# A change to a kernel

A Trainium2 kernel in raw Bass. Each change is traced through the code before it is run; then its result is given, and at the end why.

## The inputs

From the reference program:

~~~python
D_MODEL = 1024
BATCH = 1
SEQ = 512
DEPTH = 1
CHUNK = 64
Q_BLOCK = 128
HEAD_DIM = 64
N_DIFF_HEADS = 4
N_SB_HEADS = 8
DIFF_WIDTH = N_DIFF_HEADS * 2 * HEAD_DIM
SB_WIDTH = N_SB_HEADS * HEAD_DIM
MIX_WIDTH = DIFF_WIDTH + SB_WIDTH
IN_WIDTH = 3 * MIX_WIDTH
D_FF = 4 * D_MODEL
ROPE_THETA = 10000.0
NORM_EPS = 1e-6
N_MOD = 6
DEPTH_2 = 2
N_MIXERS = 2
EXPAND = 2
D_INNER = EXPAND * D_MODEL
CONV_WIDTH = 31
CONV_IN_PROJ = 3 * D_INNER
RET_HEADS = 4
RET_QK_DIM = D_MODEL // RET_HEADS
RET_V_DIM = D_INNER // RET_HEADS
RET_IN_PROJ = 2 * RET_HEADS * RET_QK_DIM + 2 * D_INNER
CHUNK_2 = 128
ROPE_BASE = 10000.0
EPS = 1e-6
N_CONV_LAYERS = (DEPTH_2 + 1) // 2
N_RET_LAYERS = DEPTH_2 // 2
_first_inputs = second_inputs
_narrow_inputs = second_inputs
M_HEADS = 8
M_DQK = 64
M_DV = 128
M_QK = M_HEADS * M_DQK
M_V = M_HEADS * M_DV
M_CONV = 4
S_HEADDIM = 64
S_INNER = D_MODEL
S_HEADS = S_INNER // S_HEADDIM
S_GROUPS = 4
S_STATE = 128
S_CONV = 4
D_FF_3 = 2752
FFN_CONV = 3
def setup_inputs(seed=0):
    out = dict(first_inputs(seed))
    for name, value in second_inputs(seed + 1).items():
        if name != "x":
            out[name + "_2"] = value
    for name, value in third_inputs(seed + 2).items():
        if name != "x":
            out[name + "_3"] = value
    return out
def setup_inputs(seed=0):
    import zlib
    import numpy as np
    out = dict(_drawn_inputs(seed))
    spreads = {}
    factors = {'mix_norm_g': 3.235, 'lambda_q1': 5.858, 'lambda_k2': 8.0, 'diff_subln_g': 4.43}
    for name, (base, spread) in spreads.items():
        noise = np.random.default_rng([zlib.crc32(name.encode()), seed]).standard_normal(out[name].shape)
        drawn = base * np.exp(spread * noise) if base else spread * noise
        out[name] = __import__('jax').numpy.asarray(drawn.astype(out[name].dtype))
    for name, factor in factors.items():
        out[name] = (out[name] * factor).astype(out[name].dtype)
    return out
~~~

## The kernel

This version passes the check below. Parts that the changes do not touch are left out, as marked.

~~~python
import math
from contextlib import ExitStack, contextmanager
import concourse.bass as bass
import numpy as np
from concourse import mybir
F32 = mybir.dt.float32
F32R = mybir.dt.float32r
I32 = mybir.dt.int32
ALU = mybir.AluOpType
ACT = mybir.ActivationFunctionType
AX_X = mybir.AxisListType.X
ds = bass.ds
P = 128
S = 512
# ... lines 15 to 17 left out
TW = 256
# ... lines 19 to 23 left out
CONV_K = 31
# ... lines 25 to 82 left out
def col(st, name, c, rows=P):
# ... lines 84 to 86 left out
def sems(nc, ctx, prefix, names):
    taken = {s.num for s in FINISHED}
    made = []
    for n in names.split():
        s = ctx.enter_context(nc.semaphore(f"{prefix}_{n}"))
        while s.num in taken:
            s = ctx.enter_context(nc.semaphore(f"{prefix}_{n}_instead_of_{s.num}"))
        made.append(s)
    CURRENT.extend(made)
    SEMS_OF.setdefault(id(ctx), []).extend(made)
    return made
class Part:
    def __init__(self, ctx):
        self.ctx, self.programs, self.inner = ctx, {}, []
# ... lines 101 to 110 left out
def meeting(nc, name):
    ctx = ExitStack()
    met, = sems(nc, ctx, name, "met")
# ... lines 114 to 142 left out
        before = meeting(nc, f"{name}{n}")
# ... lines 144 to 165 left out
def load_parts(nc, st, t):
    ctx = ExitStack()
    (cleared, const_in, rows_in, x_in, turned, params_out, xt_turned, x_out,
     lam_done, c_in, c_act, squares_in, first_rows_in) = sems(
# ... lines 170 to 174 left out
    moves, r, st.col0 = [], 0, {}
# ... lines 176 to 178 left out
        st.col0[name] = r
# ... lines 180 to 222 left out
    def _(act):
# ... lines 224 to 233 left out
        for c in range(KC):
            act.wait_ge(xt_turned, c + 1)
            act.activation(st.X[:, c, :], st.PS[:, c % 4, :], ACT.Copy).then_inc(x_out, 1)
# ... lines 237 to 263 left out
    def _(pe):
# ... lines 265 to 273 left out
        pe.transpose(st.PS[:, 7, 0:P], rows[:, 0, :], st.ident).then_inc(turned, 1)
    @part.vector
    def _(dve):
        for e, c in st.eps.items():
            ins = dve.memset(c, e)
        ins.then_inc(params_out, 1)
# ... lines 280 to 287 left out
    def _(act):
        act.wait_ge(turned, 2)
        act.activation(st.params[:, P:5 * P], st.PS[:, 4, :], ACT.Copy)
        act.activation(st.params[:, 5 * P:n_rows], st.PS[:, 5, 0:tail_rows], ACT.Copy).then_inc(params_out, 1)
# ... lines 292 to 308 left out
def modulation_parts(nc, st, t, c_act, first_turned, norm_sum):
    ctx = ExitStack()
# ... lines 311 to 313 left out
    landed = sems(nc, ctx, "ada", " ".join(f"landed{s}" for s in range(N)))
    free = sems(nc, ctx, "ada", " ".join(f"free{s}" for s in range(N)))
    asked, added, by_pe, later_added, later_summed = sems(
# ... lines 317 to 321 left out
    sums = st.A[:, 24:24 + len(by_dve), :].rearrange("p c (h n) -> p (c h) n", h=2)
# ... lines 323 to 434 left out
def norm_part(nc, st, name, src, width, eps, gain, shift=None, out=None, split=None, centre=False,
              silu=False, times=None, tmp=None, scratch=None, src_ready=None, banks=(4, 5), banks_free=None):
    ctx = ExitStack()
    n = len(src)
    squared, added, rstd_in, scaled = sems(nc, ctx, name, "squared added rstd scaled")
    total, centred = sems(nc, ctx, name, "total centred") if centre else [None, None]
    silued, timed = sems(nc, ctx, name, "silued timed") if silu else [None] * 2
    hi_in, lo_in = sems(nc, ctx, name, "hi lo") if split else [None, None]
# ... lines 443 to 465 left out
    def _(act):
# ... lines 467 to 479 left out
        def hi(c):
            if times:
                act.wait_ge(timed, c + 1)
            if shift and not silu and not out:
                act.activation(split[0][c], y[c], ACT.Identity, bias=shift[c]).then_inc(hi_in, 1)
            else:
                act.activation(split[0][c], y[c], ACT.Copy).then_inc(hi_in, 1)
        LAG = 3 if silu else 0
        for c in range(n + LAG):
            if c < n and (silu or split or shift_after):
                act.wait_ge(scaled, c + 1)
                if silu:
                    act.activation(y[c], y[c], ACT.Silu, bias=shift[c]).then_inc(silued, 1)
# ... lines 493 to 523 left out
def first_norm_parts(nc, st, src, eps, gain, shift, hi, lo, tmp, scratch, eps_in):
    ctx = ExitStack()
    squared, added, rstd_in, scaled, hi_in, lo_in = sems(nc, ctx, "n1", "squared added rstd scaled hi lo")
    sums, apply = Part(ctx), Part(ExitStack())
# ... lines 528 to 544 left out
    def _(act):
        for c in range(KC):
            act.wait_ge(scaled, c + 1)
            act.activation(hi[c], tmp[c], ACT.Identity, bias=shift[c]).then_inc(hi_in, 1)
# ... lines 549 to 562 left out
class EarlyNorm:
    def __init__(self, nc, st, name, src_seg, eps, gain, split, shift=None, inner=None, scratch=19):
        self.nc, self.st, self.src, self.eps, self.gain, self.split = nc, st, src_seg, eps, gain, split
        self.shift, self.inner = shift, inner
        self.ctx = ExitStack()
        (self.raw_hi, self.raw_lo, self.squared, self.added, self.total, self.rstd_in, self.made, self.hi_in,
         self.lo_in) = sems(
# ... lines 570 to 572 left out
        if inner:
            self.mixed, self.gained, self.rescaled = sems(nc, self.ctx, name, "mixed gained rescaled")
# ... lines 575 to 582 left out
        self.sums = [st.PS[:, 6 + k, :] for k in range(n)]
        self.rstd = st.PS[:, 6, :]
        self.scales = [1.0] if not inner else [None, 1.0]
        src_seg.after = self.after_tile
# ... lines 587 to 597 left out
    def scalar(self, act):
        st, X = self.st, self.st.X
        def squares(c):
# ... lines 601 to 605 left out
            for k, out in enumerate(self.halves_of_squares(c)):
                ins = act.activation(out, X[:, c, :], ACT.Square,
                                     scale=self.inner[0][c] if self.inner and k == 0 else D ** -0.5)
            ins.then_inc(self.squared, 1)
        def raw(c):
            act.activation(self.RH[c], X[:, c, :], ACT.Copy, scale=self.gain[c]).then_inc(self.raw_hi, 1)
# ... lines 612 to 631 left out
        for c in range(8):
            act.wait_ge(self.made, c + 1)
            y = st.PS[:, 4 + c % 2, :]
            if self.shift:
                act.activation(self.split[0][c], y, ACT.Identity, bias=self.shift[c]).then_inc(self.hi_in, 1)
            else:
                act.activation(self.split[0][c], y, ACT.Copy).then_inc(self.hi_in, 1)
        for c in range(8 * bool(self.inner)):
            act.activation(X[:, c, :], X[:, c, :], ACT.Copy, scale=self.inner[3][c]).then_inc(self.gained, 1)
# ... lines 641 to 644 left out
    def after_tile(self, dve, i, p):
        for c in (4 * i + 2 * p, 4 * i + 2 * p + 1):
# ... lines 647 to 649 left out
            if c:
                dve.wait_ge(self.squared, c + 1)
                dve.drain()
                for a, q in zip(self.acc, self.halves_of_squares(c)):
                    ins = dve.tensor_tensor(a, q, a, ALU.add)
                ins.then_inc(self.added, 1)
    def vector(self, dve):
        st, X = self.st, self.st.X
# ... lines 658 to 660 left out
        if self.inner:
# ... lines 662 to 664 left out
            dve.tensor_scalar(self.acc[1], self.sums[1], e, None, ALU.add).then_inc(self.mixed, 1)
# ... lines 666 to 699 left out
        st = self.st
# ... lines 701 to 715 left out
class CentredNorm:
    def __init__(self, nc, st, name, src_seg, eps, gain, bias, split=None, pre=None, scratch=None):
        self.st, self.src, self.gain, self.bias, self.split, self.pre = st, src_seg, gain, bias, split, pre
        self.eps = eps * pre[1] if pre else eps
        self.ctx = ExitStack()
        self.added, self.total, self.centred, self.squared, self.summed, self.rstd_in, self.scaled, self.hi_in, \
            self.lo_in = sems(nc, self.ctx, name, "added total centred squared summed rstd scaled hi lo")
        if pre:
            self.gained, = sems(nc, self.ctx, name, "gained")
            self.weight = eps ** 0.5
        scratch = st.spare if scratch is None else scratch
        spare = lambda k: scratch[:, k, :]
        self.acc, self.mean, self.rstd = spare(0), spare(1), spare(2)
        self.sq = [spare(3 + k) for k in range(4)]
        self.own = [spare(7), spare(9), spare(8), spare(9), spare(8), spare(9), spare(10), spare(11)]
        self.TOTAL, self.SUMSQ = st.PS[:, 4, :], st.PS[:, 5, :]
        src_seg.after = self.after_tile
# ... lines 733 to 738 left out
    def after_tile(self, dve, i, p):
        X = self.st.X
# ... lines 741 to 749 left out
    def tensor(self, pe):
# ... lines 751 to 757 left out
        if self.pre:
            for n, k in enumerate((0, 6, 7)):
                pe.matmul(self.SUMSQ, ones, self.own[k], start=(n == 0), stop=False)
        for c in range(KC):
            pe.wait_ge(self.squared, c + 1)
            pe.matmul(self.SUMSQ, ones, self.sq[c % 4], start=(c == 0 and not self.pre),
                      stop=(c == KC - 1)).then_inc(self.summed, 1)
    def scalar(self, act):
        st, X = self.st, self.st.X
# ... lines 767 to 769 left out
        for c in range(KC if self.pre else 0):
# ... lines 771 to 775 left out
            act.activation(X[:, c, :], X[:, c, :], ACT.Copy, scale=self.pre[0][c]).then_inc(self.gained, 1)
        for c in range(KC):
            act.wait_ge(self.centred, c + 1)
            if c >= 4:
                act.wait_ge(self.summed, c - 3)
            act.activation(self.sq[c % 4], X[:, c, :], ACT.Square).then_inc(self.squared, 1)
        act.wait_ge(self.summed, KC)
        act.activation(self.sq[0], self.SUMSQ, ACT.Ln, bias=st.eps_col(self.eps), scale=1.0 / D)
        act.drain()
        act.activation(self.rstd, self.sq[0], ACT.Exp, scale=-0.5).then_inc(self.rstd_in, 1)
        if not self.split:
            for c in range(KC):
                act.wait_ge(self.scaled, c + 1)
                act.activation(X[:, c, :], X[:, c, :], ACT.Identity, bias=self.bias[c]).then_inc(self.hi_in, 1)
            return
        for c in range(KC):
            act.wait_ge(self.scaled, c + 1)
            act.activation(self.split[0][c], X[:, c, :], ACT.Identity, bias=self.bias[c]).then_inc(self.hi_in, 1)
        for c in range(KC):
            act.wait_ge(self.lo_in, c + 1)
            act.activation(X[:, c, :], X[:, c, :], ACT.Identity, bias=self.bias[c])
    def vector(self, dve):
        X = self.st.X
# ... lines 799 to 805 left out
        def low(c):
            dve.wait_ge(self.hi_in, c + 1)
            dve.scalar_tensor_tensor(self.split[1][c], X[:, c, :], self.bias[c], self.split[0][c].bitcast(F32),
# ... lines 809 to 819 left out
def split_part(nc, st, name, src, hi, lo):
    ctx = ExitStack()
    made, hi_in, lo_in = sems(nc, ctx, name, "made hi lo")
# ... lines 823 to 825 left out
    def _(act):
        act.wait_ge(made, 1)
        for c in range(len(src)):
            act.activation(hi[c], src[c], ACT.Copy).then_inc(hi_in, 1)
# ... lines 830 to 833 left out
            dve.wait_ge(hi_in, c + 1)
            dve.tensor_tensor(lo[c], src[c], hi[c].bitcast(F32), ALU.subtract).then_inc(lo_in, 1)
    return part
class Phase:
    def __init__(self, col0, act=None, dve=None, order=None, takes=None, more=None, act_more=None, halves=None):
        self.col0, self.act, self.dve, self.more, self.act_more = col0, act, dve, more, act_more
        self.halves = halves
        self.order = order or ("act+dve" if act and dve else "act" if act else "dve")
        self.takes = takes
        self.stages = self.order in ("act+dve", "dve+act", "gate")
class Seg:
    def __init__(self, w, rhs, rounds, phases, stride=2 * TW, mode="features", row0=0, rows=D, width=TW, ready=None, pieces=None):
# ... lines 846 to 852 stand in the diff
                ph.takes = p
    def loads(self):
        return len(self.pieces) if self.pieces else 1 + (self.rows % P > 0)
    def posted_at(self, i, p):
        at = [q for q, ph in enumerate(self.phases) if ph.dve]
        return i * len(at) + (self.post0 + at.index(p) + 1)
    def staged_at(self, i, p):
        at = [q for q, ph in enumerate(self.phases) if ph.stages]
        return i * len(at) + (self.stage0 + at.index(p) + 1)
    def made_at(self, i, p):
        at = [q for q, ph in enumerate(self.phases) if ph.halves]
        return i * len(at) + (self.made0 + at.index(p) + 1)
    def result_ready(self, chunk):
        if self.made_by is not None:
            return self.posted, self.posted_at(chunk // 2, self.made_by)
        return self.posted, self.posted_at(chunk // 4, chunk // 2 % 2)
# ... lines 869 to 872 left out
    def all_ready(self, _):
        return self.posted, self.posted_at(self.rounds - 1, max(q for q, ph in enumerate(self.phases) if ph.dve))
# ... lines 875 to 881 left out
def seg_tiles(eng, seg, peel=False):
    q = len(seg.phases)
    if seg.after:
        for j in range(seg.rounds * q):
            yield seg.base + j, (seg.base + j) // 2, (seg.base + j) % 2, j // q, j % q
        return
    peel = peel or seg.early is not None
    if seg.rounds > 1:
        assert q % 2 == 0
        for p in range(q * peel):
            yield seg.base + p, (seg.base + p) // 2, (seg.base + p) % 2, 0, p
        with eng.Fori(int(peel), seg.rounds) as i:
            for p in range(q):
                yield i * q + (seg.base + p), i * (q // 2) + (seg.base + p) // 2, (seg.base + p) % 2, i, p
    else:
        for p in range(q):
            t = seg.base + p
            yield t, t // 2, t % 2, 0, p
def weights_sems(nc, name):
    ctx = ExitStack()
    return ctx, sems(nc, ctx, name, "landed0 landed1 acc_free0 acc_free1 split_done multiplied staged posted "
                                    "taken asked made rounded")
def weights_part(st, ctx, weight_sems, steps):
    landed, freed = weight_sems[0:2], weight_sems[2:4]
    split_done, multiplied, staged, posted, taken, asked, made, rounded = weight_sems[4:]
    base = stage0 = post = made0 = 0
    landings = [0, 0]
    for g in steps:
        if isinstance(g, Part):
            continue
        g.base, g.stage0, g.post0, g.posted, g.staged = base, stage0, post, posted, staged
# ... lines 913 to 927 left out
        before = sum((g.base + q) % 2 == slot for q in range(p))
# ... lines 929 to 939 left out
    def among_products(pe, g, j, ks):
# ... lines 941 to 949 left out
        for k in ks:
            for b, m in blocks:
                for n, (w, x) in enumerate(((wh, hi), (wh, lo), (wl, hi))):
# ... lines 953 to 956 left out
    def among_take(act, g, j):
# ... lines 958 to 961 left out
        ins = ph.act(act, acc_of(0), i, p)
        ins.then_inc(staged if ph.stages else freed[slot], 1)
        if ph.stages:
            act.drain().then_inc(freed[slot], 1)
    for g in steps:
        if not isinstance(g, Part) and g.among:
            g.products = lambda pe, j, ks, g=g: among_products(pe, g, j, ks)
# ... lines 969 to 972 left out
    def _(sp):
        def seg(g):
            full, rem = divmod(g.rows, P)
            body = g.w[g.row0:g.row0 + full * P, :].rearrange("(k p) n -> p k n", p=P)
            for t, turn, slot, i, p in seg_tiles(sp, g):
# ... lines 978 to 989 left out
                if g.beside_load:
                    g.beside_load(sp, i, p)
        run(steps, "sync", sp, seg)
    @part.vector
    def _(dve):
        def seg(g):
            if not any(ph.dve for ph in g.phases):
                if g.early:
                    dve.wait_ge(multiplied, g.base + SLOTS + 1)
                    g.early.take(dve, acc_of(g.base % 2))
                return
            for t, turn, slot, i, p in seg_tiles(dve, g):
                ph = g.phases[p]
                early = g.early is not None and isinstance(t, int) and t == g.base
                acc = acc_of(slot)
                if early:
                    dve.wait_ge(multiplied, t + SLOTS + 1)
                    acc = g.early.take(dve, acc)
# ... lines 1008 to 1012 left out
                ins = ph.dve(dve, acc, i, p)
                if ph.halves:
                    ins.then_inc(made, 1)
                    hi, lo = (h[:, ds(i * 4 + 2 * p, 2), :] for h in ph.halves)
                    dve.wait_ge(rounded, g.made_at(i, p))
                    ins = dve.tensor_tensor(lo, st.stage[:, p, :, :], hi.bitcast(F32), ALU.subtract)
                ins.then_inc(posted, 1)
# ... lines 1020 to 1022 left out
                if g.after:
                    g.after(dve, i, p)
        run(steps, "vector", dve, seg)
    @part.gpsimd
    def _(pool):
        pool.nop().then_inc(split_done, SLOTS)
        def seg(g):
            full, rem = divmod(g.rows, P)
            parts = [(P, slice(0, full))] + ([(rem, slice(full, full + 1))] if rem else [])
            for t, turn, slot, i, p in seg_tiles(pool, g, peel=g.beside is not None):
# ... lines 1033 to 1039 left out
                for rows, k0, k1 in [(P, k, min(k + 2, full)) for k in range(0, full, 2)] + \
                        ([(rem, full, full + 1)] if rem else []):
                    k = slice(k0, k1)
                    ins = pool.tensor_tensor(st.Wl[0:rows, slot, k, 0:g.width],
                                             st.raw_slot(slot)[0:rows, k, 0:g.width],
                                             st.Wh[0:rows, slot, k, 0:g.width].bitcast(F32), ALU.subtract)
                ins.then_inc(split_done, 1)
                if g.beside:
                    g.beside(pool, i, p)
            if g.beside:
                g.beside(pool, g.rounds, 0)
        run(steps, "gpsimd", pool, seg)
    @part.tensor
    def _(pe):
        pe.nop().then_inc(multiplied, SLOTS)
        def seg(g):
            parts = kparts(g)
            for t, turn, slot, i, p in seg_tiles(pe, g):
                pe.wait_ge(split_done, t + SLOTS + 1)
                pe.wait_ge(freed[slot], turn + 1)
                acc = acc_of(slot)
                early = g.early if g.early is not None and isinstance(t, int) and t == g.base else None
                hi, lo = g.rhs
                wh, wl = st.Wh[:, slot], st.Wl[:, slot]
                if early:
                    early.tensor_shift(pe, wh, wl)
                blocks = [(b, min(P, g.width - b * P)) for b in range(2) if g.width > b * P] \
                    if g.mode != "tokens" else [(b, TW) for b in range(NB)]
                if g.mode == "tokens":
                    order = [(k, rows, b, m) for b, m in blocks for k, rows in parts]
# ... lines 1070 to 1075 stand in the diff
                        pe.wait_ge(early.raw_lo, k + 1)
                    elif g.ready and b == 0:
                        pe.wait_ge(*g.ready(k))
                    for n, (w, x) in enumerate(((wh, hi), (wh, lo), (wl, hi))):
                        if g.mode == "tokens":
                            out = acc[:, b // 2, (b % 2) * TW:(b % 2) * TW + TW]
                            lhs, rhs = x[0:rows, k, b * P:(b + 1) * P], w[0:rows, k, 0:TW]
                        else:
                            out = acc[0:m, b, :]
                            lhs, rhs = w[0:rows, k, b * P:b * P + m], x[0:rows, k, :]
                            if early:
                                rhs = (early.RH if x is hi else early.RL)[k]
                        mm = pe.matmul(out, lhs, rhs, start=(k == parts[0][0] and n == 0),
                                       stop=(k == parts[-1][0] and n == 2))
                mm.then_inc(multiplied, 1)
        run(steps, "tensor", pe, seg)
    @part.scalar
    def _(act):
        for s in range(SLOTS):
            act.nop().then_inc(freed[s], 1)
        def round_stage(g, ph, i, p):
            act.wait_ge(made, g.made_at(i, p))
            act.activation(ph.halves[0][:, ds(i * 4 + 2 * p, 2), :], st.stage[:, p, :, :],
                           ACT.Copy).then_inc(rounded, 1)
        def seg(g):
            if not any(ph.act or ph.halves for ph in g.phases):
                return
            for t, turn, slot, i, p in seg_tiles(act, g):
# ... lines 1104 to 1110 left out
                if ph.order == "dve+act":
                    act.wait_ge(posted, g.posted_at(i, p))
# ... lines 1113 to 1115 left out
                if g.early is not None and isinstance(t, int) and t == g.base:
                    act.wait_ge(g.early.made, g.early.first_made)
                    acc = g.early.first
                ins = ph.act(act, acc, i, p)
                ins.then_inc(staged if ph.stages else freed[slot], 1)
# ... lines 1121 to 1126 left out
        run(steps, "scalar", act, seg)
    return part
def to_chunks(st, c0, func=ACT.Copy, scale=1.0, step=4):
# ... lines 1130 to 1132 left out
def to_tokens(view):
    def act(e, acc, i, p):
        return e.activation(view[:, :, ds(i * (2 * TW) + p * TW, TW)],
                            acc.rearrange("p b (h n) -> p (b h) n", h=2), ACT.Copy)
# ... lines 1137 to 1145 left out
def add_to_x(st, gate=None, x_scale=1.0):
    def dve(e, acc, i, p):
        for b in range(2):
            x = st.X[:, ds(i * 4 + (2 * p + b), 1), :]
            a = acc[:, b:b + 1, :]
            if gate is not None:
                ins = e.scalar_tensor_tensor(x, a, gate[:, ds(i * 4 + (2 * p + b), 1)], x, ALU.mult, ALU.add)
            else:
                ins = e.scalar_tensor_tensor(x, x, x_scale, a, ALU.mult, ALU.add)
        return ins
# ... lines 1156 to 1158 left out
def rope_parts(nc, st, t, tables_free, groups=((0, 4, 1), (5, 2, 6), (3, 7))):
    ctx = ExitStack()
    tables_in, rotated, by_sin, done = sems(nc, ctx, "rope", "tables_in rotated by_sin done")
    cos, sin = st.spare[:, 0, :], st.spare[:, 1, :]
# ... lines 1163 to 1165 left out
    SINED = lambda c: st.spare[:, 2 + ORDER.index(c) % 3, :]
    tables = Part(ctx)
    @tables.sync
    def _(sp):
        sp.wait_ge(*tables_free)
        sp.dma_start(st.spare[:, 0:2, :], t["rope"]).then_inc(tables_in, 16)
# ... lines 1172 to 1193 left out
def attention_part(nc, st, rope_done, hi, lo):
    ctx = ExitStack()
    (scored, maxed, exped, weighted, turned, wt_copied, summed, squared, ss_in, rstd_in, head_out) = sems(
        nc, ctx, "diff", "scored maxed exped weighted turned wt_copied summed squared ss rstd head_out")
    z_in, logged, sp_in, joined, suffixed, a_in, pv_done, pair_out, opened, hi_in, lo_in = sems(
        nc, ctx, "stick", "z logged softplus joined suffixed a pv pair_out opened hi lo")
    later_of, first_of = (lambda h: 2 * h + 1), (lambda h: 2 * h + 2)
    DH, SH, scale = DIFF_W // P, 8, 64 ** -0.5
# ... lines 1202 to 1204 left out
    SQ, LN, RSTD = st.A[:, 30, :], st.spare[:, 0, :], st.A[:, 31, :]
# ... lines 1206 to 1224 left out
    def _(pe):
# ... lines 1226 to 1245 left out
        def weigh(n):
# ... lines 1247 to 1253 left out
            if qb == NB - 1:
                mm.then_inc(summed, 1)
# ... lines 1256 to 1332 left out
    def _(act):
# ... lines 1334 to 1359 left out
        def copy_pair(c):
            act.wait_ge(pv_done, 2 * c + 2)
            act.activation(st.A[:, 12 + c, :], S_OUT, ACT.Copy).then_inc(pair_out, 1)
# ... lines 1363 to 1371 left out
        def copy_wt(n):
            act.wait_ge(turned, n + 1)
            w = (n % NB + 1) * P
            act.activation(WT(n)[:, 0:w], TURNED[:, 0:w], ACT.Copy).then_inc(wt_copied, 1)
        def head_square(h):
            act.wait_ge(summed, h + 1)
# ... lines 1378 to 1387 left out
        def high(c):
            if c < DH:
                act.wait_ge(head_out, c + 1)
            act.activation(hi[c], RESULT[c], ACT.Copy).then_inc(hi_in, 1)
# ... lines 1392 to 1496 left out
def rotary_parts(nc, st, t, memory_free, chunk_ready):
    ctx = ExitStack()
    pos_in, angled, sine = sems(nc, ctx, "rotary", "pos angled sine")
    R = lambda n: st.spare[:, n, :]
# ... lines 1501 to 1504 left out
    def _(sp):
        sp.wait_ge(*memory_free)
        sp.dma_start(posi, t["positions_2"].to_broadcast([P, S])).then_inc(pos_in, 16)
# ... lines 1508 to 1511 left out
        act.activation(half_sin, ang, ACT.Sin, scale=0.5).then_inc(sine, 1)
# ... lines 1513 to 1546 left out
def retention_part(nc, st, t):
    ctx = ExitStack()
    decay_in, scored, decayed, pv_done, copied, squared, added, ss_in, rstd_in, normed = sems(
        nc, ctx, "ret", "decay scored decayed pv copied squared added ss rstd normed")
    Dm = lambda h: st.spare[:, h, :]
    W = lambda h, b: st.spare[:, 4 + 4 * (h % 2) + b, :]
    SUM = lambda h: st.spare[:, 12 + h % 2, :]
    SQ = lambda h, e: st.spare[:, 14 + (3 * h + e) % 2, :] if e else SUM(h)
    O = lambda h, e: st.A[:, (2 * h, 2 * h + 1, 8 + 2 * h, 9 + 2 * h)[e], :]
    part, release = Part(ctx), Part(ExitStack())
    @part.sync
    def _(sp):
        sp.dma_start(st.spare[:, 0:4, :], t["decay"]).then_inc(decay_in, 16)
# ... lines 1560 to 1593 left out
    def _(act):
# ... lines 1595 to 1600 left out
        for h in range(RET_HEADS):
            if h >= 2:
                act.wait_ge(normed, 4 * (h - 1))
            for e in range(4):
# ... lines 1605 to 1608 left out
                act.activation(O(h, e), st.PS[:, 2 + e, :], ACT.Copy).then_inc(copied, 1)
# ... lines 1610 to 1613 left out
    def _(dve):
        dve.wait_ge(decay_in, 16)
        def decay(h, b):
# ... lines 1617 to 1620 left out
            dve.tensor_tensor(W(h, b)[:, 0:S - b * P], st.PS[:, n % 2, 0:S - b * P],
                              Dm(h)[:, 0:S - b * P], ALU.mult).then_inc(decayed, 1)
# ... lines 1623 to 1658 left out
def gates_parts(nc, st, rows_ready):
    ctx = ExitStack()
    biased, logged, scanned, turned, m_ready, floor_in = sems(nc, ctx, "gates", "biased logged scanned turned m floor")
# ... lines 1662 to 1695 left out
    def _(act):
# ... lines 1697 to 1700 left out
        act.activation(t1, t1, ACT.Exp, scale=-1.0)
        act.drain()
        act.activation(t1, t1, ACT.Ln, bias=1.0).then_inc(logged, 1)
        act.wait_ge(m_ready, 1)
        act.activation(floor, t2, ACT.Exp, scale=-1.0).then_inc(floor_in, 1)
# ... lines 1706 to 1715 left out
def mlstm_part(nc, st, beside, rows_beside):
    ctx = ExitStack()
    (scored, spread, exped, weighted, pv_done, kept, squared, measured, rstd_in, scaled, turned, head_out) = sems(
        nc, ctx, "ml", "scored spread exped weighted pv kept squared measured rstd scaled turned head_out")
    V = heads_with_one(st)
    W = lambda h, b: st.spare[:, 4 + 8 * (h % 2) + b, :]
    O = lambda h: st.A[:, 17 + h, :]
    negM = st.Bh[:, 0:2, :]
    SQ = lambda h, q: st.A[:, 25 + 2 * (h % 2), q * P:(q + 1) * P]
    table = lambda k: st.A[:, 26, 32 * k:32 * k + 32]
    SS, T, LN, R, FLOOR = (table(k) for k in range(5))
# ... lines 1727 to 1794 left out
    def _(act):
        def squares(h):
# ... lines 1797 to 1799 left out
            for q in range(NB):
                ins = act.activation(SQ(h, q), O(h)[:, q * P:(q + 1) * P], ACT.Square,
                                     accum_out=SS[:, NB * h + q:NB * h + q + 1])
            ins.then_inc(squared, 1)
# ... lines 1804 to 1813 left out
        for h in range(M_HEADS):
            for b in range(NB):
# ... lines 1816 to 1818 left out
                act.activation(W(h, b)[:, at(b)], SPREAD(h)[:, at(b)], ACT.Exp,
                               bias=st.cols[:, 16 * b + h:16 * b + h + 1]).then_inc(exped, 1)
# ... lines 1821 to 1838 left out
    def _(dve):
# ... lines 1840 to 1853 left out
        def scale(h):
            dve.wait_ge(rstd_in, h // GROUP + 1)
            for q in range(NB):
                o = O(h)[:, q * P:(q + 1) * P]
                ins = dve.tensor_scalar(o, o, R[:, NB * h + q:NB * h + q + 1], None, ALU.mult)
            ins.then_inc(scaled, 1)
# ... lines 1860 to 1892 left out
def steps_parts(nc, st, rows_ready):
    ctx = ExitStack()
    biased, logged, rate_in, dt_in, summed, ended, decayed, turned, free, cols_in = sems(
# ... lines 1896 to 1902 left out
    def _(dve):
# ... lines 1904 to 1919 left out
        dve.drain().then_inc(summed, 1)
        for b in range(NB):
            ins = dve.tensor_scalar(left[:, b * P:(b + 1) * P], total[:, b * P:(b + 1) * P],
                                    total[:, b * P + P - 1:b * P + P], -1.0, ALU.subtract, ALU.mult)
        ins.then_inc(ended, 1)
# ... lines 1925 to 1935 left out
    def _(act):
# ... lines 1937 to 1942 left out
        act.activation(t1, t1, ACT.Exp, scale=-1.0)
        act.drain()
        act.activation(t1, t1, ACT.Ln, bias=1.0).then_inc(logged, 1)
        act.wait_ge(summed, 1)
# ... lines 1947 to 1951 left out
    def _(pe):
        pe.wait_ge(dt_in, 1)
        pe.wait_ge(summed, 1)
# ... lines 1955 to 1961 left out
def mamba_inputs_part(nc, st, name, first, x_ready, banks_free):
    ctx = ExitStack()
    turned, scaled = sems(nc, ctx, name, "turned scaled")
# ... lines 1965 to 1985 left out
def mamba_parts(nc, st, b_ready, x_done):
    ctx = ExitStack()
    (bt_in, bt_kept, end_in, dec_in, cb_in, kept, xd_in, s_in, state_in, spread, exped, weighted, pv_done, crossed,
     joined, turned, out_in) = sems(
# ... lines 1990 to 1995 left out
    W = lambda h: (st.spare[:, 4, :], st.spare[:, 5, :], st.spare[:, 15, :], st.extra[:, 0, :])[h % 4]
# ... lines 1997 to 1999 left out
    R = S_HEADS // S_GROUPS
# ... lines 2001 to 2030 left out
    def _(act):
        for b in range(NC):
            act.wait_ge(bt_in, b + 1)
            act.activation(BT[b], st.PS[:, 4 + b, :], ACT.Copy).then_inc(bt_kept, 1)
        act.wait_ge(end_in, 1)
        act.activation(st.spare[:, 9, 192:256], st.PS[:, 7, 0:64], ACT.Copy).then_inc(dec_in, 1)
# ... lines 2037 to 2113 left out
    def _(act):
        act.wait_ge(s_in, 1)
        act.activation(STATE[0], S_NEW, ACT.Copy).then_inc(state_in, 1)
        for h in range(S_HEADS):
# ... lines 2118 to 2120 left out
            for q in range(NB):
                ins = act.activation(W(h)[:, q * P:(q + 1) * P], st.PS[:, h % 2, q * P:(q + 1) * P], ACT.Exp,
                                     bias=st.cols[:, 16 * q + h:16 * q + h + 1])
            ins.then_inc(exped, 1)
# ... lines 2125 to 2179 left out
def group_norm_parts(nc, st, src, gain, hi, lo, src_ready):
    ctx = ExitStack()
    squared, ss_in, rstd_in, scaled, hi_in, done = sems(nc, ctx, "gn", "squared ss rstd scaled hi done")
    SQ = lambda c: st.spare[:, 8 + c, :]
# ... lines 2184 to 2197 left out
    def _(act):
        act.preload_act_table_set(EXP_AND_LOG)
        for g in range(S_GROUPS):
            act.wait_ge(ss_in, g + 1)
            act.activation(SQ(2 * g), st.PS[:, 4 + g, :], ACT.Ln, bias=st.eps_col(1e-6), scale=1.0 / (2 * P))
            act.drain()
            act.activation(SQ(2 * g), SQ(2 * g), ACT.Exp, scale=-0.5).then_inc(rstd_in, 1)
        for c in range(8):
            act.wait_ge(scaled, c + 1)
            act.activation(hi[c], src[c], ACT.Copy).then_inc(hi_in, 1)
# ... lines 2208 to 2219 left out
def store_part(nc, st, out, chunk_done):
    ctx = ExitStack()
    turned, half_copied, vector_copied, scalar_copied, stored = sems(
# ... lines 2223 to 2227 left out
    def _(pe):
        for c in range(KC):
            pe.wait_ge(*chunk_done(c))
            for b in range(NB):
                mm = pe.transpose(st.PS[:, 2 * b + c // 4, (c % 4) * P:(c % 4 + 1) * P],
                                  st.X[:, c, b * P:(b + 1) * P], st.ident)
# ... lines 2234 to 2243 left out
    def _(act):
        act.wait_ge(turned, 8)
        for b in range(2):
            act.activation(Y[:, b, half(1)], st.PS[:, 2 * b + 1, :], ACT.Copy).then_inc(scalar_copied, 1)
# ... lines 2248 to 2258 left out
def short_conv(st, e, out, acc, taps, weight, rows):
    for back in range(taps):
        for b, m in enumerate(rows):
            w = weight(taps - 1 - back, b, m)
            if back == 0:
                ins = e.tensor_scalar(out[0:m, b, :], acc[0:m, b, :], w, None, ALU.mult)
            else:
                ins = e.scalar_tensor_tensor(out[0:m, b, back:S], acc[0:m, b, 0:S - back], w,
                                             out[0:m, b, back:S], ALU.mult, ALU.add)
        if back < taps - 1:
            e.drain()
    return ins
def param(st, name, c, m=P):
    return st.params[0:m, ds(c + st.col0[name], 1)]
def conv_tiles(st, w, rhs, n, col0, dst, name, bias, taps, first=0):
    def dve(e, acc, i, p):
        return short_conv(st, e, st.A[:, ds(i * 4 + (dst + 2 * p), 2), :], acc, taps,
                          lambda k, b, m: param(st, f"{name}{k}", i * 4 + (2 * p + b + first)), (P, P))
    def act(e, acc, i, p):
        for b in range(2):
            x = st.A[:, ds(i * 4 + (dst + 2 * p + b), 1), :]
            ins = e.activation(x, x, ACT.Silu, bias=param(st, bias, i * 4 + (2 * p + b + first)))
        return ins
# ... lines 2282 to 2289 stand in the diff
    sums = st.PS[:, 4:8, :]
    halfway = st.spare[:, 5:7, :]
    wts = st.spare[:, 9, 0:2 * CONV_K].rearrange("p (k b) -> p k b", b=2)
# ... lines 2293 to 2298 stand in the diff
        for b in range(2):
            e.memset(U[:, b, 0:pad], 0.0)
    def sigmoid(e, acc, i, p):
        e.wait_ge(gate_free, i * 2 + (p // 3 + 1))
        e.sem_inc(going, 1)
        return e.activation(gate, acc, ACT.Sigmoid)
    def silu(e, acc, i, p):
# ... lines 2306 to 2319 stand in the diff
            ins.then_inc(products, 1)
    def glu(e, acc, i, p):
        e.tensor_copy(wts, weights[:, :, ds(i * 4 + 2 * (p // 3), 2)])
        e.tensor_tensor(U[:, 0, pad:pad + S], acc[:, 0, :], gate[:, 0, :], ALU.mult)
        e.drain().then_inc(half_in, 1)
        e.tensor_tensor(U[:, 1, pad:pad + S], acc[:, 1, :], gate[:, 1, :], ALU.mult)
        return e.drain()
    def add_products(e, i, p):
        first = isinstance(i, int) and i == 0 and p < 3
        if first and p == 2:
            rescale(e)
        if first or p % 3 == 2 or isinstance(i, int) and i == 4:
            return
        add_half(e, i * 2 + (p // 3 - 1), p % 3)
    def add_half(e, pair, half):
        e.wait_ge(products, pair * BESIDE + (half + 1) * (BESIDE // 2))
        if half == 0:
            e.sem_inc(going, 1)
        for k in range(1, BESIDE // 2) if half == 0 else range(BESIDE // 2, BESIDE):
            ins = e.tensor_tensor(pool_sum, pool_sum, PROD[k], ALU.add)
            if k == 1:
                ins.then_inc(gate_free, 1)
            e.drain()
        if half == 1:
# ... lines 2344 to 2362 stand in the diff
                   Phase(h * TW, dve=glu, takes=3 * h, more=conv, act_more=act_products),
                   Phase(2 * D_INNER + h * TW, act=silu)]
    seg = Seg(w, rhs, 4, phases, stride=2 * TW)
    seg.beside = add_products
    seg.first_sums = lambda e: add_half(e, 7, 0)
    seg.last_sums = lambda e: add_half(e, 7, 1)
# ... lines 2369 to 2374 stand in the diff
def conv_norm_parts(nc, st, name, src, eps, gain, shift, times, split, conv_in):
    ctx = ExitStack()
    (pivot_in, early_summed, rest_read, rest_summed, centred_p, centred_v, squared, added, var_in, rstd_in, scaled,
     silued, timed, hi_in, lo_in) = sems(
        nc, ctx, name, "pivot_in early_summed rest_read rest_summed centred_p centred_v squared added var_in "
                       "rstd scaled silued timed hi lo")
    n, width = len(src), D_INNER
    EARLY, BY_POOL, HALF, RING = 10, 10, 8, 5
    LATE = (14, 15)
    by_vector = [*LATE, *range(BY_POOL, LATE[0])]
    order = [*range(BY_POOL), *by_vector]
    TOTAL, SUMSQ, REST = st.PS[:, 0, :], st.PS[:, 1, :], st.PS[:, 2, :]
    pivot, logs = st.spare[:, 7, :], st.spare[:, 12, :]
    pivot_v, offset, rstd, square_mean = (st.PS[:, k, :] for k in range(3, 7))
    rest, rest_sq = st.spare[:, 14, :], st.spare[:, 13, :]
    ring = [st.spare[:, 3, :], st.spare[:, 4, :], st.spare[:, 8, :], st.extra[:, 0, :], st.extra[:, 1, :]]
# ... lines 2391 to 2394 left out
    def _(pe):
# ... lines 2396 to 2410 left out
        for m, c in enumerate(LATE):
# ... lines 2412 to 2421 left out
    def _(act):
        act.drain()
        act.wait_ge(early_summed, 1)
        act.activation(pivot, TOTAL, ACT.Copy, scale=1.0 / (EARLY * P)).then_inc(pivot_in, 1)
        act.activation(pivot_v, TOTAL, ACT.Copy, scale=1.0 / (EARLY * P)).then_inc(pivot_in, 1)
        for k, c in enumerate(order):
# ... lines 2428 to 2436 left out
        act.activation(logs, square_mean, ACT.Ln, bias=st.eps_col(eps))
        act.drain()
        act.activation(rstd, logs, ACT.Exp, scale=-0.5).then_inc(rstd_in, 1)
        def silu(c):
            act.wait_ge(scaled, c + 1)
            act.activation(src[c], src[c], ACT.Silu, bias=shift[c]).then_inc(silued, 1)
        def hi(c):
            act.wait_ge(timed, c + 1)
            act.activation(split[0][c], src[c], ACT.Copy).then_inc(hi_in, 1)
# ... lines 2446 to 2466 left out
    def _(dve):
        dve.drain()
        dve.wait_ge(pivot_in, 2)
        for n_late, c in enumerate(by_vector):
# ... lines 2471 to 2514 left out
    part.second_half, part.beside = second_half, behind_first_tile
    return part
def gated_ffn_steps(nc, st, t, H, B, first_ready):
# ... lines 2518 to 2520 left out
    def pair(g, j0, rounds, width, ready):
# ... lines 2522 to 2528 left out
        def gate_silu(e, acc, i, p):
            for b, m in enumerate(rows):
                x = gate[0:m, ds(i * 2 + (j0 + b), 1), :]
                ins = e.activation(x, x, ACT.Silu, bias=param(st, "fgb", chunk(i, b), m))
            return ins
        def product(e, acc, i, p):
# ... lines 2535 to 2545 left out
            for b, m in enumerate(rows):
                ins = e.tensor_tensor(at(B[1], b, m), at(val, b, m), at(B[0], b, m).bitcast(F32), ALU.subtract)
            return ins
        c0 = g * D + j0 * P
        seg = Seg(wu, H, rounds, [Phase(c0, act=gate_silu, dve=gate_conv, order="dve+act"),
                                  Phase(FFN3 + c0, dve=product, takes=0)], stride=TW, width=width, ready=ready)
        seg.made_by = 1
# ... lines 2553 to 2566 left out
def program(nc, t, out):
    ctx = ExitStack()
    st = Store()
# ... lines 2570 to 2573 left out
    with ctx:
        base = -(-nc.sbuf_base // 32) * 32
        st.Bh, st.Bl = sb("Bh", [P, KC, S], F32R), sb("Bl", [P, KC, S], F32R)
        st.spare = nc.alloc_sbuf_tensor_at("spare", [P, 2 * KC, S], F32, offset=base)
        assert nc.sbuf_base >= base + 2 * KC * S * 4
        st.X = sb("X", [P, KC, S])
        early = -(-nc.sbuf_base // 32) * 32
        st.A = sb("A", [P, 32, S])
        st.early = nc.alloc_sbuf_tensor_at("early", [P, 2 * KC, S], F32R, offset=early)
        assert nc.sbuf_base == early + 32 * S * 4
        st.raw = sb("raw", [P, 8, S])
        st.Wh, st.Wl = sb("Wh", [P, SLOTS, KC, TW], F32R), sb("Wl", [P, SLOTS, KC, TW], F32R)
        st.Hh, st.Hl = sb("Hh", [P, KC, S], F32R), sb("Hl", [P, KC, S], F32R)
        st.params = sb("params", [P, 8 * P])
        st.squares = sb("squares", [P, len(CONST_SQ), P])
        st.round_sq = sb("round_sq", [P, 3, P], F32R)
        st.ident_r, st.causal_neg_r, st.strict_neg_r = (st.round_sq[:, k, :] for k in range(3))
        st.small = sb("small", [P, 16])
        st.cols = sb("cols", [P, 128])
        mod = sb("mod", [P, 64])
        st.heads = sb("heads", [16, 8])
        st.skip = sb("skip", [P, 8])
        st.inv_freq = sb("inv_freq", [P, 1])
        misc = sb("misc", [P, 8])
        st.extra = sb("extra", [P, 2, S])
        st.vec = sb("vec", [P, KC, 2], F32R)
        st.vec_sum = sb("vec_sum", [P, 8])
        st.gain_3_4 = sb("gain_3_4", [P, 2 * KC])
        st.PS = ctx.enter_context(nc.psum_tensor("PS", [P, 8, S], F32))
        st.mod, st.gain = mod[:, 0:48], mod[:, 48:64]
        st.neg_lam, st.subln = misc[:, 0:1], misc[:, 1:2]
        st.eps = {1e-6: misc[:, 2:3], 1e-5: misc[:, 3:4], 1e-5 * 1e-6: misc[:, 4:5]}
        st.eps_col = lambda e: st.eps[e]
        st.sq = {n: st.squares[:, k, :] for k, n in enumerate(CONST_SQ)}
        st.ident, st.ones = st.sq["ident"], st.sq["ones"]
        st.raw_slot = lambda s: st.raw[:, 4 * s:4 * s + 4, :].rearrange("p c (h n) -> p (c h) n", h=2)
        st.stage = st.A[:, 28:32, :].rearrange("p (s b) n -> p s b n", s=2)
        A = lambda a, n: chunks(st.A, a, n)
        X = chunks(st.X, 0, KC)
        H, B = (st.Hh, st.Hl), (st.Bh, st.Bl)
        halves = lambda pair: (chunks(pair[0], 0, KC), chunks(pair[1], 0, KC))
        both = (chunks(st.Hh, 0, 8) + chunks(st.Bh, 0, 8), chunks(st.Hl, 0, 8) + chunks(st.Bl, 0, 8))
# ... lines 2616 to 2619 left out
        def first_steps():
# ... lines 2621 to 2634 left out
            beside = ((), (0, 1, 2, 3), (), (), (4,), (5, 6), (7,), (8, 9), (10,), (11, 12), (13,), (14, 15))
# ... lines 2636 to 2743 left out
        def fourth_steps():
# ... lines 2745 to 2752 left out
            waiting = [st.spare[:, 8:10, :], st.spare[:, 10:12, :], st.spare[:, 2:4, :], st.A[:, 29:31, :]]
            def wait_for_sigmoid(e, acc, i, p):
                return e.activation(waiting[2 * i + p], acc, ACT.Copy)
            def other_gate():
                part = Part(ExitStack())
                @part.scalar
                def _(act):
                    for j, x in enumerate(waiting):
# ... lines 2761 to 2824 left out
~~~

## The check

Each version is built for the chip and then run in the instruction-level simulator with its race detector on. The run must end, and the outputs must be finite and agree with the reference within bounds. A version can fail by a data race, a semaphore race, a deadlock, NaN or inf, wrong values, a read of memory that it has not written, or a refusal by the build. The simulator fills memory that was never written with NaN and refuses most reads of bytes that still belong to an earlier tile. The race detector takes semaphore waits and drains, with what follows from them, as order. Queue order serves between TensorE's matmuls and transposes, except in the row-tile case below; on another engine it does not order a compute instruction's write after an earlier compute instruction's read, whatever the distance. It also counts as data races, when nothing orders them, two engines on one PSUM bank and 32-partition quadrant, reads included; two matmuls from different row tiles of one tiling mode into one bank and quadrant; and two Pool instructions in which different Q7 cores both read or both write the same 16 partitions, the cores being counted from each operand's start partition. A wait on an engine's compute instruction covers its earlier compute instructions. Most reads of SBUF or PSUM bytes last written under another tensor's name are refused, padding included.

## Change 1, to the kernel above

~~~diff
--- before.py
+++ after.py
@@ -846,7 +846,7 @@
         self.w, self.rhs, self.rounds, self.phases, self.mode = w, rhs, rounds, phases, mode
         self.row0, self.rows, self.stride, self.width, self.ready = row0, rows, stride, width, ready
         self.k_order, self.pieces = None, pieces
-        self.made_by = self.beside = self.beside_load = self.after = self.early = None
+        self.made_by = self.beside = self.beside_load = self.after = self.early = self.within = None
         self.among = False
         for p, ph in enumerate(phases):
             if ph.order == "act+dve" and ph.takes is None:
@@ -1070,6 +1070,8 @@
                 else:
                     order = [(k, rows, b, m) for k, rows in parts for b, m in blocks]
                 for k, rows, b, m in order:
+                    if g.within and k == 2 and b == 0:
+                        g.within(pe, i, p)
                     if early and b == 0:
                         if k == 3:
                             early.tensor_sums(pe)
@@ -2282,8 +2284,8 @@
     return tiles(w, rhs, n, col0, act=act, dve=dve, order="dve+act")
 def conv_module_steps(nc, st, w, rhs, rescale):
     ctx = ExitStack()
-    products, half_in, begun, gate_free, pool_done, going, summed = sems(
-        nc, ctx, "dw", "products half_in begun gate_free pool_done going summed")
+    products, half_in, begun, diagonals, tapped, gate_free, pool_done, going, summed = sems(
+        nc, ctx, "dw", "products half_in begun diagonals tapped gate_free pool_done going summed")
     pad = CONV_K - 1
     U = st.spare[:, 0:3, :].rearrange("p c n -> p (c n)")[:, 0:2 * (S + 32)].rearrange("p (b n) -> p b n", b=2)
     gate = st.spare[:, 3:5, :]
@@ -2293,6 +2295,8 @@
     pool_sum = st.spare[:, 10:12, :]
     PROD = (pool_sum, gate, st.spare[:, 12:14, :], st.spare[:, 14:16, :], st.extra[:, :, :], st.A[:, 14:16, :])
     BESIDE = len(PROD)
+    BY_TENSOR = (BESIDE, BESIDE + 2)
+    diagonal = [st.spare[:, 8, h * 2 * P:(h + 1) * 2 * P] for h in range(2)]
     dw0 = st.col0["dw0"]
     weights = st.params[:, dw0:dw0 + 16 * CONV_K].rearrange("p (k c) -> p k c", c=16)
     def clear(e):
@@ -2306,14 +2310,16 @@
         return e.activation(st.A[:, ds(i * 4 + (16 + 2 * (p // 3)), 2), :], acc, ACT.Silu)
     def act_products(e, i, p):
         e.wait_ge(half_in, i * 2 + (p // 3 + 1))
-        for n in range(2):
-            for b in range(2):
-                if n == 0 and b == 1:
-                    e.wait_ge(seg.posted, seg.posted_at(i, p))
-                k = BESIDE + n
-                e.activation(sums[:, 2 * (k % 2) + b, :], U[:, b, k:k + S], ACT.Identity,
-                             bias=param(st, "conv_dw_b_2", i * 4 + (2 * (p // 3) + b)) if n == 0 else 0.0,
-                             scale=wts[:, k, b:b + 1]).then_inc(begun, 1)
+        for n, k in enumerate(BY_TENSOR):
+            ins = e.activation(diagonal[p // 3][:, n * P:(n + 1) * P], st.ident, ACT.Copy, scale=wts[:, k, 0:1])
+        ins.then_inc(diagonals, 1)
+        bias = lambda b: param(st, "conv_dw_b_2", i * 4 + (2 * (p // 3) + b))
+        for k, b in ((BESIDE + 1, 0), (BESIDE + 1, 1), (BESIDE, 1)):
+            if (k, b) == (BESIDE + 1, 1):
+                e.wait_ge(seg.posted, seg.posted_at(i, p))
+            e.activation(sums[:, 2 * (k % 2) + b, :], U[:, b, k:k + S], ACT.Identity,
+                         bias=bias(b) if k == BESIDE or b == 0 else 0.0,
+                         scale=wts[:, k, b:b + 1]).then_inc(begun, 1)
         for k in range(BESIDE):
             for b in range(2):
                 ins = e.activation(PROD[k][:, b, :], U[:, b, k:k + S], ACT.Copy, scale=wts[:, k, b:b + 1])
@@ -2344,19 +2350,37 @@
             e.drain().then_inc(pool_done, 1)
     def conv(e, i, p):
         h = p // 3
-        for k in range(BESIDE + 2, CONV_K):
-            for b in range(2):
-                if k < BESIDE + 4:
-                    e.wait_ge(begun, i * 8 + (4 * h + 2 * (k - BESIDE - 2) + b + 1))
-                s = sums[:, 2 * (k % 2) + b, :]
+        def tap(k, n, both=(0, 1)):
+            for b in both:
+                s = sums[:, 2 * n + b, :]
                 e.scalar_tensor_tensor(s, U[:, b, k:k + S], wts[:, k, b:b + 1], s, ALU.mult, ALU.add)
-            if k % 2:
+        taps = range(BESIDE + 3, CONV_K)
+        ALONE = 4
+        e.wait_ge(begun, i * 6 + (3 * h + 2))
+        for k in taps[:ALONE]:
+            tap(k, 1)
+            e.drain()
+        e.wait_ge(begun, i * 6 + (3 * h + 3))
+        tap(BESIDE + 2, 0, (1,))
+        e.wait_ge(tapped, i * 2 + (h + 1))
+        for n, k in enumerate(taps[ALONE:]):
+            tap(k, 1 - n % 2)
+            if n % 2:
                 e.drain()
         e.drain()
         e.wait_ge(pool_done, i * 2 + (h + 1))
         e.tensor_tensor(halfway, sums[:, 0:2, :], pool_sum, ALU.add)
         e.drain()
         e.tensor_tensor(st.A[:, ds(i * 4 + 2 * h, 2), :], halfway, sums[:, 2:4, :], ALU.add).then_inc(summed, 2)
+    def taps_of_first(pe, i, p):
+        if p % 3 != 2:
+            return
+        h = p // 3
+        pe.wait_ge(diagonals, i * 2 + (h + 1))
+        for n, k in enumerate(BY_TENSOR):
+            mm = pe.matmul(sums[:, 0, :], diagonal[h][:, n * P:(n + 1) * P], U[:, 0, k:k + S],
+                           start=(n == 0), stop=(n == 1))
+        mm.then_inc(tapped, 1)
     phases = []
     for h in range(2):
         phases += [Phase(D_INNER + h * TW, act=sigmoid, order="gate"),
@@ -2369,6 +2393,7 @@
     clearing = Part(ctx)
     clearing.vector(clear)
     clearing.gpsimd(lambda e: e.nop().then_inc(gate_free, 1))
+    seg.within = taps_of_first
     seg.chunk_ready = lambda c: (summed, c + 1)
     seg.all_posted = lambda: (seg.posted, seg.posted_at(3, 4))
     return clearing, seg
~~~

### Trace

1. The diff, hunk by hunk.
 - `Seg.__init__` gains `within = None`.
 - The PE loop calls `g.within(pe, i, p)` at `k == 2 and b == 0`.
 - `conv_module_steps` gains semaphores `diagonals` and `tapped`.
 - `BY_TENSOR = (6, 8)` is added, with `diagonal`, two halves of `spare[:, 8, :]`, 256 columns each.
 - `act_products` builds two diagonals, then starts three sums instead of four, so `begun` rises by 3 per pair.
 - `conv` on VectorE gets a new tap order, two `begun` waits and one `tapped` wait.
 - `taps_of_first` adds two matmuls into `sums[:, 0, :]`, and `seg.within` is set to it.
 - `sums` is `PS[:, 4:8, :]`, so `sums[:, 0..3, :]` are banks 4, 5, 6, 7.

2. Is every tap of the 31 counted once? `BESIDE` is the length of `PROD`, which is 6.
 - Taps 0 to 5 go through `PROD` and Pool, unchanged.
 - For b=0, taps 6 and 8 come from PE into bank 4, and tap 7 from ScalarE into bank 6.
 - For b=1, tap 6 goes to bank 5 and tap 7 to bank 7 by ScalarE. Tap 8 is added by `tap(BESIDE + 2, 0, (1,))` into bank 5.
 - `taps = range(9, 31)` has 22 entries. The first four, 9 to 12, go to banks 6 and 7; the other 18, 13 to 30, alternate between 6/7 and 4/5.
 - The bias enters b=0 at k=7, since `b == 0`, and b=1 at k=6. (7, 1) gets 0.0. Each channel gets it once, so the arithmetic agrees.

3. Diagonal values and operands. `st.ident` times `wts[:, k, 0:1]` puts channel p's weight at row p, column p, so `lhsT.T @ rhs` multiplies each channel row of `U[:, 0, k:k + S]` by its own weight. The widths are 128 and 512 fp32, and the output is one bank. `U` has 544 columns per b, and 8+512 = 520 stays inside. `start` on n=0 clears bank 4 only, while the tile's open group sits in its own accumulator. The lines defining `acc_of` are left out; nothing printed gives it bank 4.

4. Are the diagonals ordered against PE? ScalarE writes both and increments `diagonals` on the second, which covers the first. For i=0, h=0, PE waits for 1; for i=1, h=1, for 4; for i=3, h=1, for 8. The overwrite of `diagonal[h]` one round later follows `half_in` of that pair. VectorE raised that on a drain after the earlier `conv` had waited on `tapped`. The same chain protects `U[:, 0]` from being rewritten by `glu` while PE reads it.

5. Could PE write bank 4 while VectorE still reads it for the previous pair? The last read there is the `halfway` instruction. The next `glu` passes `e.drain().then_inc(half_in, 1)`, ScalarE waits for that, and PE waits for ScalarE's `diagonals`. At the first pair, ScalarE's earlier bank accesses precede its own `diagonals` increment, and VectorE's precede `half_in`. That chain closes it.

6. ScalarE's starts. (7, 0) follows `half_in`, and (7, 1) and (6, 1) follow `seg.posted`, whose instruction is the drain returned by `glu`. The increments land at 1, 2, 3 for pair 0, at 4, 5, 6 for i=0, h=1, and at 22, 23, 24 for i=3, h=1. `conv` waits for `i*6 + 3h + 2` before banks 6 and 7, and for `+ 3` before bank 5. With i=3, h=1 these are 23 and 24. ScalarE's write of bank 5 runs beside VectorE on 6 and 7, which are different banks.

7. Can the new waits form a cycle? PE at tile 2 of a group waits for `diagonals`. That needs `glu` of tile 1, whose products PE issued earlier, and the sigmoid of tile 0. `act_products` is attached to the tile 1 phase and does not need tile 2's products. Its diagonals come before its long product loop. Pool's `add_half` for this pair comes at later tiles. VectorE's `tapped` wait needs only that PE call. No cycle appears in the printed lines.

8. How often does `within` fire? In features mode the order is k outer and b inner, so `k == 2, b == 0` occurs once per tile, and `p % 3 != 2` leaves tiles 2 and 5. `tapped` reaches 1, 2, ..., 8, matching `i * 2 + (h + 1)`.

9. VectorE's own dependencies in `conv`, pair 0. Taps 9 to 12 each touch banks 6 and 7 and are each followed by `e.drain()`, so those are ordered. Then come, in this order:
 - wait `begun` 3;
 - tap 8, b=1: reads and writes bank 5;
 - wait `tapped` 1;
 - n=0, tap 13: banks 6, 7, with no drain because `n % 2` is 0;
 - n=1, tap 14: bank 4, then bank 5;
 - drain.
Does anything order tap 8's accumulation in bank 5 before tap 14's reading and writing of the same 512 columns?

10. The `tapped` wait is met by PE's matmul, which depends on `diagonals` and earlier work and not on tap 8. It may already be met when VectorE arrives. The preceding drain is the one after tap 12, issued before tap 8; the next comes after tap 14. Between them stand three instructions: 13 b=0, 13 b=1 and 14 b=0. The Trainium skill's VectorE page warns that the engine's pipeline flush does not make a same-engine read-after-write safe without a semaphore. It also measured one intervening operation as removing the stale read on silicon, so the chip may well give right values. The check, however, does not let queue order place a write after an earlier read on VectorE, whatever the distance, and tap 14 writes bank 5 that tap 8 read. Only a drain or a wait that reaches tap 8 would order it, and neither stands there.

11. The replaced loop did have that order: taps 8 and 9 touched four different banks, then drained on `k % 2`. The new single tap 8 sits outside the pairing. Later pairs 15/16 up to 29/30 each touch 6/7 and 4/5 once and then drain, so they hold. The final drains before `halfway` hold too. The lapse repeats in all eight pairs.

12. Weighing. The unordered access to bank 5 between tap 8 and tap 14 is present in the program order on every schedule. The remaining semaphore counts, WAR chains, bank choices and tap arithmetic close. The forecast is a data race on `sums[:, 1, :]`. The residual doubt is whether the detector accepts three instructions' distance on one engine.

Verdict before the run: it fails with a data race (chance of passing: 14 in 100).

### Result

The version failed with a data race.

~~~text
RaceCondition: Single-core race (core 0)
READ(PS) without proper synchronization with prior op WRITE(PS) which is DVE instruction #600, but this READ is only synchronized with DVE instructions through #599.
Prior Instruction I-13694 : DVE TensorScalarPtr wait:S[dw_begun]>=3 out=[dt.float32@PS_set+2560:[[4096, 128], [1, 512]]] in=[dt.float32@spare_49_set+552:[[8192, 128], [1, 512]], dt.float32@spare_49_set+4625:[[8192, 128], [1, 1]], dt.float32@PS_set+2560:[[4096, 128], [1, 512]]] op0=AluOpType.mult reverse0=False op1=AluOpType.add reverse1=False apply_transpose=False is_tensor_scalar_addr=False is_scalar_tensor_tensor=True is_tensor_tensor_scan=False negate_second_output=False 
Current Instruction I-13699 : DVE TensorScalarPtr out=[dt.float32@PS_set+2560:[[4096, 128], [1, 512]]] in=[dt.float32@spare_49_set+558:[[8192, 128], [1, 512]], dt.float32@spare_49_set+4637:[[8192, 128], [1, 1]], dt.float32@PS_set+2560:[[4096, 128], [1, 512]]] op0=AluOpType.mult reverse0=False op1=AluOpType.add reverse1=False apply_transpose=False is_tensor_scalar_addr=False is_scalar_tensor_tensor=True is_tensor_tensor_scan=False negate_second_output=False 
~~~

## Trying a fix

Steps 9 to 11 found this. DVE #600, I-13694, is tap 8 on bank 5 (`PS_set+2560`, `U` offset 552); I-13699 is tap 14 (558). Synchronization reaches only #599. A drain directly after `tap(BESIDE + 2, 0, (1,))` supplies the order in every pair.

~~~diff
--- before.py
+++ after.py
@@ -2363,4 +2363,5 @@
         e.wait_ge(begun, i * 6 + (3 * h + 3))
         tap(BESIDE + 2, 0, (1,))
+        e.drain()
         e.wait_ge(tapped, i * 2 + (h + 1))
         for n, k in enumerate(taps[ALONE:]):
~~~

The drain puts tap 8's write of bank 5 before tap 14's read and write there, in all eight pairs. It changes no semaphore count and waits only for VectorE's own earlier work, so it adds no cycle. Taps 9 to 12 and the later pairs already have drains. The remaining risk is a fault hidden behind this one, most likely on `spare[:, 8, :]`, whose earlier and later users stand partly in left-out lines. Chance of passing: 86 in 100.

The patched version passed the check.

The run confirms that the drain orders tap 8 before tap 14 and that the check finds no further fault behind this one, on `spare[:, 8, :]` included. The patched version was not run on a chip. It cures the fault for the check and keeps the whole change. It also orders tap 13 after tap 8, which the fault does not need, since tap 13 uses other banks; a drain between taps 13 and 14 looks sufficient by the code.

## Why change 1 failed

The deciding rule is the check's: only waits and drains, with what follows from them, order a VectorE read after an earlier VectorE write. The distance between the two does not. Before the change, each pass over the four banks ended in the drain under `if k % 2:`, so no bank was updated twice without one. The Trainium skill's VectorE page measured one intervening operation as removing a stale read. Three stand here, so a chip likely gives right values (not run).

On a chip. Only the checker objects to this; by the code and the pages no harm to the result on a chip follows (not run).

The trace in hindsight. Steps 9 and 10 decided it, and they hold: no drain stands between the two updates of bank 5, and the `tapped` wait does not reach the first. Step 10 argued from the write after the earlier read; the message reports the read after the earlier write, on the same two instructions. The result settles the doubt in step 12: three instructions of distance on VectorE are not accepted as order. Step 3 rested on the left-out lines of `acc_of`, as it said, and step 8 on the left-out `kparts`; the patched version passed with both as they were.

To carry over. When an accumulation loop on VectorE is regrouped and one tap is taken out ahead of the pairing, list the bytes each instruction touches (here a whole bank) and check that a drain, or a wait that depends on the earlier instruction, stands between two updates of the same bytes.
